# Hybrid transformer block with HGRN, attention and 32-expert mixture of experts

A Trainium2 kernel in raw Bass, and a series of changes to it. Each change is traced through the code, then its result is given.

The kernel normalises 512 rows, runs four recurrence heads and eight attention heads, adds the residual, and routes each row to four of 32 experts. In the front part PE fills the eight PSUM banks in turn, and `bank_full` and `bank_free` count each bank's fills and releases. In the expert part `sp` streams weight chunks through a ring of six, the scalar and vector engines split them into high and low parts, and PE multiplies. Pool gathers rows from `normed_dram` and adds each finished block into `acc_dram` with an accumulating indirect DMA, one at a time. A final loop of at most 16 trips handles overflow blocks, after which `sp` loads the sums for the last normalisation; semaphores with running counts order all of it.

## The inputs

The reference program's inputs, by name, type and shape:

~~~text
x: float32 [1, 512, 1024]
norm1_g: float32 [1, 1024]
w_in: float32 [1, 1024, 3584]
hgrn_lb_logits: float32 [2, 512]
hgrn_norm_g: float32 [1, 512]
attn_norm_g: float32 [1, 512]
w_out: float32 [1, 1024, 1024]
norm2_g: float32 [1, 1024]
router_w: float32 [1, 1024, 32]
router_b: float32 [1, 32]
w_up: float32 [1, 32, 1024, 2048]
b_up: float32 [1, 32, 2048]
w_down: float32 [1, 32, 1024, 1024]
b_down: float32 [1, 32, 1024]
final_norm_g: float32 [1024]
~~~

## The kernel

This version passes the check below. Parts that the changes do not touch are left out, as marked.

~~~python
from contextlib import ExitStack
import numpy as np
import concourse.bass as bass
from concourse import mybir
F32 = mybir.dt.float32
F32R = mybir.dt.float32r
I32 = mybir.dt.int32
ALU = mybir.AluOpType
ACT = mybir.ActivationFunctionType
AX = mybir.AxisListType
P = 128
SEQ = 512
TT = SEQ // P
D = 1024
DK = D // P
HALF = D // 2
HH = 4
AH = 8
DH = HALF // AH
CH = 32
NCH = SEQ // CH
NE = 32
TOPK = 4
NF = 2 * D
EPS = 1e-6
ALPHA = 1.702
LIMIT = 7.0
PATTERNS = ((128, 1), (512, 4), (2048, 16))
MAXX = 16
NEG = -1e30
RAW = 6
SPL = 4
UPC = DK
DNC = DK // 2
NC = UPC + DNC
# ... lines 36 to 63 left out
def hybrid_moe_block(nc, x, norm1_g, w_in, lb_logits, hgrn_g, attn_g, w_out, norm2_g, router_w,
# ... lines 65 to 69 left out
    normed_dram = nc.dram_tensor("normed_rows", (SEQ + P, D), F32, kind="Internal").ap()
    acc_dram = nc.dram_tensor("residual_rows", (SEQ + P, D), F32, kind="Internal").ap()
    ctx = ExitStack()
    with ctx:
        sems = {}
        def S(name):
            if name not in sems:
                sems[name] = ctx.enter_context(nc.semaphore(name))
            return sems[name]
        top = [16512]
        def at(name, shape, dt=F32):
            size = int(np.prod(shape[1:])) * 4
            t = nc.alloc_sbuf_tensor_at(name, shape, dt, offset=top[0])
            top[0] += -(-size // 32) * 32
            return t
        CW = max(b for _, b in where.values())
        C = at("shape_consts", [P, CW])
        def cst(name):
            a, b = where[name]
            return C[:, a:b]
# ... lines 90 to 97 left out
        X = at("x_rows", [P, TT, D])
        HT = at("h_T", [P, DK, SEQ])
        Wb = at("w_buf", [P, 2, DK, 512])
        fk0 = top[0]
        F = at("f_T", [P, HH, SEQ])
        K = at("k_T", [P, HH, SEQ])
        Q = at("q_T", [P, HH, SEQ])
        G = at("gate_T", [P, HH, SEQ])
        V = at("v_rows", [P, TT, HALF])
        AQ = at("aq_T", [P, 4, SEQ])
        AK = at("ak_T", [P, 4, SEQ])
        AV = at("av_rows", [P, TT, HALF])
        QE = at("q_mid", [P, 2, SEQ])
        KE = at("k_mid", [P, 2, SEQ])
        QB = at("q_start", [P, 2, SEQ])
        KD = at("k_end", [P, 2, SEQ])
        B = at("log_decay", [P, SEQ])
        DD = at("decay_to_mid", [P, SEQ])
        DE = at("decay_to_end", [P, SEQ])
        KDT = at("k_end_rows", [P, 2, TT, P])
        A = at("intra_T", [P, 2, TT, P])
        ST = at("states", [P, NCH, P])
        R = at("o_norm", [P, SEQ])
        RM = at("o_mean", [P, SEQ])
        RN = at("o_newton", [P, SEQ])
        SQ = at("o_sq", [P, SEQ])
        OA = at("attn_rows", [P, TT, HALF])
# ... lines 125 to 127 left out
        E = at("scores", [P, 2, 1280])
# ... lines 129 to 132 left out
        LG = nc.alloc_sbuf_tensor_at("router_work", [P, 12, TT * NE], F32, offset=fk0 + 4 * 8192)
        XN = nc.alloc_sbuf_tensor_at("x_scaled", [P, TT, D], F32, offset=fk0)
# ... lines 135 to 140 left out
        ZR = nc.alloc_sbuf_tensor_at("zero_rows", [P, D], F32, offset=fk0 + 7 * 8192)
# ... lines 142 to 146 left out
        XG = at("gathered", [P, D])
        xh = at("x_high", [P, DK, P], F32R)
        xl = at("x_low", [P, DK, P], F32R)
        GL = at("glu", [P, D])
        LN = at("lin", [P, D])
        SG = at("sig", [P, D])
        ah = at("a_high", [P, DK, P], F32R)
        al = at("a_low", [P, DK, P], F32R)
        Y = at("y_rows", [P, D])
        SEL = at("slot_sel", [P, TT, P])
        BSU = at("bias_sel_up", [64, P], F32R)
        BSD = at("bias_sel_down", [64, P], F32R)
        IDXG = at("gather_rows", [P, 1], I32)
        IDXS = at("scatter_rows", [P, 1], I32)
# ... lines 161 to 164 left out
        XF = nc.alloc_sbuf_tensor_at("final_rows", [P, TT, D], F32, offset=shared)
        GF = nc.alloc_sbuf_tensor_at("final_g_rows", [P, D], F32, offset=shared + 16384)
        YF = nc.alloc_sbuf_tensor_at("final_out", [P, TT, D], F32, offset=shared + 16384 + 4096)
        PS = ctx.enter_context(nc.psum_tensor("psum", [P, 8, 512], F32))
# ... lines 169 to 183 left out
        CNT = nc.alloc_sbuf_tensor_at("counts_i", [P, 64], I32, offset=top[0] + 1152)
# ... lines 185 to 188 left out
        def hgrn_head_jobs(h):
            return [("kdT", h), ("sc", h)] + [("kv", h, j) for j in range(4)]
# ... lines 191 to 206 left out
        bank_free = [S(f"bank_free{b}") for b in range(8)]
        def bank(*name):
            return PS[:, number[name] % 8, :]
        def full(eng, *name):
            n = number[name]
            eng.wait_ge(bank_full[n % 8], n // 8 + 1)
        def freed(eng, *name):
            n = number[name]
            eng.wait_ge(bank_free[n % 8], n // 8 + 1)
        def free_sem(*name):
            return bank_free[number[name] % 8]
        def full_sem(*name):
            return bank_full[number[name] % 8]
        GROUPS = {"f": 1, "g": 3, "q": 0, "v": 2, "aq": 4, "ak": 5, "av": 6}
        GORDER = ["f", "g", "q", "v", "aq", "ak", "av"]
        KB = {0: 0, 1: 512, 3: 896, 2: 1024}
        EOFF = [128 * i * (i + 1) // 2 for i in range(TT)]
        U = PS[:, 0:4, :]
        Yp = PS[:, 4:6, :]
        T = PS[:, 6:8, :].rearrange("p b (k m) -> p (b k) m", m=P)
        Tflat = PS[:, 6:8, :].rearrange("p b f -> p (b f)")
        Uflat = PS[:, 0:4, :].rearrange("p b (f two) -> p (b f) two", two=2)
        Yflat = PS[:, 4:6, :].rearrange("p b f -> p (b f)")
        raw_landed = [S(f"raw_landed{s}") for s in range(RAW)]
        wh_ready, wl_ready, chunk_used = S("wh_ready"), S("wl_ready"), S("chunk_used")
        t_full, t_free = S("t_full"), S("t_free")
        sel_ready, idxg_ready, idxs_ready = S("sel_ready"), S("idxg_ready"), S("idxs_ready")
        gathered, acc_added = S("gathered"), S("acc_added")
        xh_ready, ah_ready, bsu_ready, bsd_ready = S("xh_ready"), S("ah_ready"), S("bsu_ready"), S("bsd_ready")
        u_free, g_ready, sig_ready, a_ready = S("u_free"), S("g_ready"), S("sig_ready"), S("a_ready")
        y_ready = S("y_ready")
        class Chunks:
            def __init__(self, reg, mul, off):
                self.reg, self.mul, self.off = reg, mul, off
            def count(self, n, extra=0):
                return self.reg * self.mul + (self.off + n + extra)
            def slot(self, n, ring):
                return (self.off + n) % ring
            def turn(self, n, ring):
                return self.reg * (self.mul // ring) + (self.off + n) // ring
            def starts(self, n):
                return self.off + n if self.mul == 0 else NC + n
        CHUNKS = [("up", c) for c in range(UPC)] + [("down", c) for c in range(DNC)]
        FIRST = Chunks(0, 0, 0)
        END = Chunks(0, 0, UPC + NC * (NE - 1))
        def main_chunks(e):
            return Chunks(e, NC, UPC - NC)
        def over_chunks(j):
            return Chunks(j, NC, NC * NE)
        SEL0, X0, SEL1, SEL2, X1 = range(5)
        def use_a(e):
            return e * 3 + 5
        def use_sel(e):
            return e * 3 - 3
        def use_x(e):
            return e * 3 + 1
        OVER = 5 + 3 * (NE - 1) + 1
        block = ctx.enter_context(nc.Block())
        @block.sync
        def _(sp):
# ... lines 267 to 296 left out
            sp.wait_ge(S("zero_rows"), 1)
            sp.dma_start(acc_dram[SEQ:SEQ + P, :], ZR[:, :]).then_inc(S("rows_out"), 16)
            sp.dma_start(normed_dram[SEQ:SEQ + P, :], ZR[:, :]).then_inc(S("rows_out"), 16)
            for i in range(TT):
                for n in range(2):
                    freed(sp, "x2", i, n)
            sp.dma_start(accv, X[:, :, :]).then_inc(S("rows_out"), 16)
            sp.wait_ge(S("h2_rows"), TT)
            sp.dma_start(norv, H2[:, :, :]).then_inc(S("rows_out"), 16)
            sp.wait_ge(S("front_done"), 1)
            sp.wait_ge(S("rows_out"), 64)
            def step(q, e_up, e_down, chunks):
                for n, (kind, c) in enumerate(CHUNKS):
                    e = e_up if kind == "up" else e_down
                    if e is None:
                        continue
                    m = n if e_up is not None else n - UPC
                    if q.starts(m) >= RAW:
                        sp.wait_ge(wl_ready, q.count(m, 1 - RAW))
                    if kind == "up":
                        src = w_up[bass.ds(e, 1), c * P:(c + 1) * P, :].rearrange("e p n -> p (e n)")
                        dst = raw[:, q.slot(m, RAW), :]
                    else:
                        src = w_down[bass.ds(e, 1), 2 * c * P:2 * (c + 1) * P, :].rearrange("e (t p) n -> p (e t) n", p=P)
                        dst = raw[:, q.slot(m, RAW), :].rearrange("p (t n) -> p t n", t=2)
                    sp.dma_start(dst, src).then_inc(raw_landed[q.slot(m, RAW)], 16)
            step(FIRST, 0, None, CHUNKS)
            with sp.Fori(1, NE) as e:
                step(main_chunks(e), e, e - 1, CHUNKS)
            step(END, None, NE - 1, CHUNKS)
            sp.wait_ge(S("items_ready"), 1)
            nx = sp.value_load(CNT[0:1, 0:1], min_val=0, max_val=MAXX)
            with sp.Fori(0, MAXX) as j:
                with sp.If(nx > j):
                    ex = sp.value_load(CNT[0:1, bass.ds(j + MAXX, 1)], min_val=0, max_val=NE - 1)
                    step(over_chunks(j), ex, ex, CHUNKS)
            sp.wait_ge(acc_added, (nx + NE) * 16)
            sp.dma_start(GF[:, :], final_g.rearrange("(o d) -> o d", o=1).to_broadcast([P, D])).then_inc(S("gf_in"), 16)
            for i in range(TT):
                sp.dma_start(XF[:, i, :], accv[:, i, :]).then_inc(S(f"xf_in{i}"), 16)
            outv = out.rearrange("(t p) d -> p t d", p=P)
            for i in range(TT):
                sp.wait_ge(S("out_ready"), i + 1)
                sp.dma_start(outv[:, i, :], YF[:, i, :]).then_inc(S("stored"), 16)
            sp.wait_ge(S("stored"), 16 * TT)
        @block.gpsimd
        def _(pool):
            pool.memset(one_row[:, :], 1.0).then_inc(S("one_row"), 1)
            pool.wait_ge(S("attn_read"), AH)
            pool.memset(ZR[:, :], 0.0).then_inc(S("zero_rows"), 1)
            def gather(g, x_before):
                pool.wait_ge(idxg_ready, g + 1)
                if x_before is not None:
                    pool.wait_ge(t_full, x_before + 1)
                pool.indirect_dma_start(XG[:, :], None, normed_dram, bass.IndirectOffsetOnAxis(IDXG[:, 0:1], 0)
                                        ).then_inc(gathered, 16)
            def scatter(q):
                pool.wait_ge(y_ready, q + 1)
                pool.wait_ge(idxs_ready, q + 1)
                pool.wait_ge(acc_added, q * 16)
                pool.indirect_dma_start(acc_dram, bass.IndirectOffsetOnAxis(IDXS[:, 0:1], 0), Y[:, :], None,
                                        compute_op=ALU.add).then_inc(acc_added, 16)
            gather(0, None)
            gather(1, X0)
            gather(2, X1)
            gather(3, use_x(2))
            with pool.Fori(2, NE) as e:
                scatter(e - 2)
                gather(e + 2, use_x(e + 1))
            scatter(NE - 2)
            scatter(NE - 1)
            pool.wait_ge(S("items_ready"), 1)
            nx = pool.value_load(CNT[0:1, 0:1], min_val=0, max_val=MAXX)
            with pool.Fori(0, MAXX) as j:
                with pool.If(nx > j):
                    gather(j + NE + 2, None)
                    scatter(j + NE)
        def rsqrt_guess(act, r, mean):
            act.activation(r, mean, ACT.Ln).then_inc(S("rsqrt_ln"), 1)
            rsqrts[0] += 1
            act.wait_ge(S("rsqrt_ln"), rsqrts[0])
            act.activation(r, r, ACT.Exp, scale=-0.5).then_inc(S("rsqrt_guess"), 1)
        rsqrts = [0]
        def hgrn_exps(act, h):
            b = h % 2
            if h >= 2:
                full(act, "o", h - 2)
            act.wait_ge(S("decays"), 3 * h + 3)
            act.activation(QE[:, b, :], DD[:, :], ACT.Exp).then_inc(S("exps"), 1)
            act.activation(KE[:, b, :], DD[:, :], ACT.Exp, scale=-1.0).then_inc(S("exps"), 1)
            act.activation(KD[:, b, :], DE[:, :], ACT.Exp).then_inc(S("exps"), 1)
            act.activation(QB[:, b, :], B[:, :], ACT.Exp).then_inc(S("exps"), 1)
            act.activation(dec[:, NCH * b:NCH * (b + 1)], B[:, CH - 1::CH], ACT.Exp).then_inc(S("exps"), 1)
        @block.scalar
        def _(act):
            for i in range(TT):
                act.wait_ge(S(f"x_in{i}"), 16)
                if i:
                    act.wait_ge(S("ss1"), i)
                act.activation(junk[:, :], X[:, i, :], ACT.Square, accum_out=ss1[:, i:i + 1]).then_inc(S("ss1"), 1)
            act.wait_ge(S("mean_eps"), 1)
            rsqrt_guess(act, r1, ss1)
            for i in range(TT):
                act.wait_ge(S("r1"), 1)
                act.activation(XN[:, i, :], X[:, i, :], ACT.Copy, scale=r1[:, i:i + 1]).then_inc(S("xn"), 1)
            freed(act, "vec")
            for k in range(1, DK, 2):
                full(act, "hT", k)
                act.activation(HT[:, k, :], bank("hT", k), ACT.Copy, scale=g1c[:, k:k + 1]
                               ).then_inc(free_sem("hT", k), 1)
            act.wait_ge(S("lb_shifted"), 1)
            act.activation(lbe[:, :], lbe[:, :], ACT.Exp).then_inc(S("lb_exp"), 1)
            for h in range(HH):
                full(act, "f", h)
                act.activation(F[:, h, :], bank("f", h), ACT.Sigmoid).then_inc(free_sem("f", h), 1)
            for h in range(HH):
                full(act, "g", h)
                act.activation(G[:, h, :], bank("g", h), ACT.Sigmoid).then_inc(S("g_sig"), 1)
            for h in range(HH):
                full(act, "q", h)
                act.activation(Q[:, h, :], bank("q", h), ACT.Copy).then_inc(free_sem("q", h), 1)
            for h in range(HH):
                act.wait_ge(S("f_ready"), h + 1)
                act.activation(F[:, h, :], F[:, h, :], ACT.Ln).then_inc(S("log_f"), 1)
            for g, buf in (("v", V), ("aq", AQ), ("ak", AK), ("av", AV)):
                for j in range(4):
                    full(act, g, j)
                    act.activation(buf[:, j, :], bank(g, j), ACT.Copy).then_inc(free_sem(g, j), 1)
                    if (g, j) == ("v", 3):
                        hgrn_exps(act, 0)
            def end_rows(h):
                full(act, "kdT", h)
                act.activation(KDT[:, h % 2, :, :], bank("kdT", h).rearrange("p (t m) -> p t m", m=P), ACT.Copy
                               ).then_inc(free_sem("kdT", h), 1)
            end_rows(0)
            for h in range(HH):
# ... lines 433 to 436 left out
                if h:
                    full(act, "ss", h - 1)
                act.activation(SQ[:, :], bank("o", h), ACT.Square).then_inc(S("o_sq"), 1)
                freed(act, "ss", h)
                rsqrt_guess(act, R[:, :], RM[:, :])
            for h in range(AH):
# ... lines 443 to 447 left out
                for c in range(3):
# ... lines 449 to 454 left out
                    act.activation(PTs[:, h % 2, lo:hi], bank("pt", h, c)[:, 0:hi - lo], ACT.Copy
                                   ).then_inc(free_sem("pt", h, c), 1)
            act.wait_ge(S("mean_eps"), 2)
            rsqrt_guess(act, ra, ssa)
            for j in range(4):
                full(act, "oT", j)
                act.activation(HT[:, 4 + j, :], bank("oT", j), ACT.Copy, scale=agc[:, j:j + 1]
                               ).then_inc(free_sem("oT", j), 1)
            for i in range(TT):
                for n in range(2):
                    freed(act, "x2", i, n)
                if i:
                    act.wait_ge(S("ss2"), i)
# ... lines 468 to 470 left out
            for k in range(1, DK, 2):
                full(act, "h2T", k)
                act.activation(HT[:, k, :], bank("h2T", k), ACT.Copy).then_inc(free_sem("h2T", k), 1)
            act.wait_ge(S("lg_shifted"), 1)
            act.activation(LG[:, 1, :], LG[:, 1, :], ACT.Exp).then_inc(S("lg_exp"), 1)
            def cast(q, n, m):
                act.wait_ge(raw_landed[q.slot(m, RAW)], (q.turn(m, RAW) + 1) * 16)
                if q.starts(m) >= SPL:
                    act.wait_ge(chunk_used, q.count(m, 1 - SPL))
                act.activation(wh[:, q.slot(m, SPL), :], raw[:, q.slot(m, RAW), :], ACT.Copy).then_inc(wh_ready, 1)
            def x_high(e, use):
                act.wait_ge(t_full, use + 1)
                act.activation(xh[:, :, :].rearrange("p k m -> p (k m)"), Tflat, ACT.Copy).then_inc(xh_ready, 1)
            def a_high(q, use):
                act.wait_ge(t_full, use + 1)
                act.activation(ah[:, :, :].rearrange("p k m -> p (k m)"), Tflat, ACT.Copy).then_inc(ah_ready, 1)
            def sigmoid(q):
                act.wait_ge(g_ready, q + 1)
                act.activation(SG[:, :], GL[:, :], ACT.Sigmoid, scale=ALPHA).then_inc(sig_ready, 1)
            def gated(q, column, down_chunks_end):
                act.wait_ge(chunk_used, down_chunks_end)
                act.wait_ge(acc_added, q * 16)
                act.activation(Y[:, :], Yflat, ACT.Copy, scale=slot_t[:, bass.ds(column, 1), 1:2].rearrange("p a b -> p (a b)")
                               ).then_inc(y_ready, 1)
            def step(e, q, up, down, y):
                for n in range(NC):
                    if (n < UPC and up) or (n >= UPC and down):
                        cast(q, n, n if up else n - UPC)
                    if n == 0 and y:
                        gated(e - 2, e - 2, q.count(0, 0))
                    if n == 3 and down:
                        a_high(e - 1, use_a(e - 1))
                    if n == 9 and up:
                        sigmoid(e)
                    if n == 10 and up:
                        x_high(e + 1, use_x(e + 1) if down else X1)
# ... lines 507 to 517 left out
            act.wait_ge(S("items_ready"), 1)
            nx = act.value_load(CNT[0:1, 0:1], min_val=0, max_val=MAXX)
            with act.Fori(0, MAXX) as j:
                with act.If(nx > j):
# ... lines 522 to 530 left out
            for i in range(TT):
                act.wait_ge(S(f"xf_in{i}"), 16)
                act.activation(YF[:, i, :], XF[:, i, :], ACT.Square, accum_out=ss1[:, i:i + 1]).then_inc(S("ssf"), 1)
            act.wait_ge(S("mean_eps"), 4)
            rsqrt_guess(act, r1, ss1)
        @block.vector
        def _(dve):
            link_count = [0]
            def link(ins):
                link_count[0] += 1
                ins.then_inc(S("dve_link"), 1)
                dve.wait_ge(S("dve_link"), link_count[0])
            def mean_eps(dst, src, n):
                dve.tensor_scalar(dst, src, 1.0 / n, EPS, ALU.mult, ALU.add).then_inc(S("mean_eps"), 1)
            guesses = [0]
            def refined(r, mean, tmp):
                guesses[0] += 1
                dve.wait_ge(S("rsqrt_guess"), guesses[0])
                link(dve.tensor_tensor(tmp, r, r, ALU.mult))
                link(dve.scalar_tensor_tensor(tmp, tmp, -0.5, mean, ALU.mult, ALU.mult))
                return dve.scalar_tensor_tensor(r, tmp, 1.5, r, ALU.add, ALU.mult)
            def spread(col, n):
                return col.unsqueeze(2).broadcast_to([P, col.shape[1], n])
            dve.wait_ge(S("ss1"), TT)
            mean_eps(ss1, ss1, D)
            refined(r1, ss1, rtmp[:, 0:TT]).then_inc(S("r1"), 1)
            full(dve, "vec")
            dve.tensor_copy(vec_T, bank("vec")[:, 0:24]).then_inc(free_sem("vec"), 1)
            freed(dve, "vec")
            for k in range(0, DK, 2):
                full(dve, "hT", k)
                dve.tensor_scalar(HT[:, k, :], bank("hT", k), g1c[:, k:k + 1], None, ALU.mult
                                  ).then_inc(free_sem("hT", k), 1)
            link(dve.tensor_tensor(lbm, lbc[:, 0:4], lbc[:, 4:8], ALU.max))
            link(dve.tensor_tensor(lbe[:, 0:4], lbc[:, 0:4], lbm, ALU.subtract))
            dve.tensor_tensor(lbe[:, 4:8], lbc[:, 4:8], lbm, ALU.subtract).then_inc(S("lb_shifted"), 1)
            dve.wait_ge(S("lb_exp"), 1)
            link(dve.tensor_tensor(lbz, lbe[:, 0:4], lbe[:, 4:8], ALU.add))
# ... lines 569 to 571 left out
            for h in range(HH):
                freed(dve, "f", h)
                link(dve.tensor_scalar(F[:, h, :], F[:, h, :], oml[:, h:h + 1], lb[:, h:h + 1], ALU.mult, ALU.add))
                dve.tensor_scalar(K[:, h, :], F[:, h, :], -1.0, 1.0, ALU.mult, ALU.add).then_inc(S("f_ready"), 1)
            for h in range(HH):
                dve.wait_ge(S("g_sig"), h + 1)
                dve.scalar_tensor_tensor(G[:, h, :], G[:, h, :], hgc[:, h:h + 1], bank("g", h), ALU.mult, ALU.mult
                                         ).then_inc(free_sem("g", h), 1)
            def chunked(ap):
                return ap.rearrange("p (c s) -> p c s", s=CH)
# ... lines 582 to 594 left out
            def scaled(h):
                b = h % 2
                dve.wait_ge(S("exps"), 5 * h + 5)
                if h == 0:
                    freed(dve, "q", 3)
                for buf, by in ((QE, Q), (KE, K), (KD, K), (QB, Q)):
                    dve.tensor_tensor(buf[:, b, :], buf[:, b, :], by[:, h, :], ALU.mult).then_inc(S("qk_scaled"), 1)
            decays(0)
            scaled(0)
            for h in range(HH):
                b = h % 2
                full(dve, "sc", h)
                dve.scalar_tensor_tensor(A[:, b, :, :], bank("sc", h).rearrange("p (t m) -> p t m", m=P), 3e38,
                                         cst("chunk_causal").unsqueeze(1).broadcast_to([P, TT, P]), ALU.min, ALU.mult
                                         ).then_inc(free_sem("sc", h), 1)
                if h + 1 < HH:
                    decays(h + 1)
# ... lines 612 to 618 left out
                for c in range(1, NCH):
# ... lines 620 to 625 left out
                    if c >= NCH - 4:
                        last = {NCH - 4: 3, NCH - 3: 0, NCH - 2: 1, NCH - 1: 2}[c]
                        ins.then_inc(free_sem("kv", h, last), 1)
                        if c < NCH - 1:
                            freed(dve, "kv", h, last)
                    else:
                        link(ins)
                full(dve, "ss", h)
                dve.tensor_scalar(RM[:, :], bank("ss", h), 1.0 / P, EPS, ALU.mult, ALU.add).then_inc(free_sem("ss", h), 1)
                freed(dve, "ss", h)
                link(refined(R[:, :], RM[:, :], RN[:, :]))
                link(dve.tensor_tensor(R[:, :], R[:, :], G[:, h, :], ALU.mult))
                dve.tensor_tensor(HT[:, h, :], bank("o", h), R[:, :], ALU.mult).then_inc(free_sem("o", h), 1)
            def masked_max(h):
                for i in range(TT):
                    full(dve, "qk", h, i)
                    n = TT * (h % 2) + i
                    if h >= 2:
                        full(dve, "pt", h - 2, 2)
                    dve.tensor_tensor_reduce(E[:, h % 2, EOFF[i]:EOFF[i] + P * (i + 1)], bank("qk", h, i)[:, 0:P * (i + 1)],
                                             cst("pairs")[:, (TT - 1 - i) * P:], 1.0, -3e38, ALU.add, ALU.max,
                                             mx[:, n:n + 1]).then_inc(free_sem("qk", h, i), 1)
                    freed(dve, "qk", h, i)
                    dve.tensor_scalar(nmx[:, n:n + 1], mx[:, n:n + 1], -DH ** -0.5, None, ALU.mult
                                      ).then_inc(S("neg_max"), 1)
            masked_max(0)
            for h in range(AH):
# ... lines 653 to 655 left out
                if h >= 2:
                    full(dve, "pv", h - 2)
                dve.tensor_copy(PTs[:, h % 2, 512:1024], bank("pt", h, 1)).then_inc(free_sem("pt", h, 1), 1)
                dve.wait_ge(S("probs"), TT * (h + 1))
                b = TT * (h % 2)
                link(dve.reciprocal(rden[:, b:b + TT], den[:, b:b + TT]))
                full(dve, "pv", h)
                dve.tensor_tensor(OA[:, :, h * DH:(h + 1) * DH], bank("pv", h)[:, 0:TT * DH].rearrange("p (t d) -> p t d", d=DH),
                                  spread(rden[:, b:b + TT], DH), ALU.mult).then_inc(free_sem("pv", h), 1)
                freed(dve, "pv", h)
                oh = OA[:, :, h * DH:(h + 1) * DH]
# ... lines 667 to 677 left out
            for i in range(TT):
                for n in range(2):
                    full(dve, "x2", i, n)
                    dve.tensor_tensor(X[:, i, n * 512:(n + 1) * 512], X[:, i, n * 512:(n + 1) * 512], bank("x2", i, n), ALU.add
                                      ).then_inc(free_sem("x2", i, n), 1)
            dve.wait_ge(S("ss2"), TT)
            mean_eps(ss2, ss2, D)
# ... lines 685 to 689 left out
            for k in range(0, DK, 2):
                full(dve, "h2T", k)
                dve.tensor_copy(HT[:, k, :], bank("h2T", k)).then_inc(free_sem("h2T", k), 1)
            def lgv(n):
                return LG[:, n, :].rearrange("p (t e) -> p t e", e=NE)
# ... lines 695 to 748 left out
            dve.wait_ge(S("items_ready"), 1)
            dve.wait_ge(S("rows_out"), 64)
            full(dve, "pos")
            dve.tensor_copy(CNT[:, 2:3], last[:, NE - 1:NE]).then_inc(S("front_done"), 1)
            def make_sel(col, offset=None):
                for i in range(TT):
                    p_col = pos_t[:, i, bass.ds(col, 1)]
                    if offset is None:
                        ins = dve.tensor_scalar(SEL[:, i, :], cst("iota"), p_col, None, ALU.is_equal)
                    else:
                        ins = dve.tensor_scalar(SEL[:, i, :], cst("iota"), p_col, offset, ALU.subtract, ALU.is_equal)
                    ins.then_inc(sel_ready, 1)
            def slot_rows(g, use, col, before=True):
                dve.wait_ge(t_full, use + 1)
                if before:
                    dve.wait_ge(gathered, g * 16)
                dve.tensor_tensor(IDXG[:, 0:1], Tflat[:, 0:1], cst("dump_row")[:, 0:1], ALU.add).then_inc(idxg_ready, 1)
                dve.tensor_tensor(slot_t[:, bass.ds(col, 1), :].rearrange("p a b -> p (a b)"), Tflat[:, 0:2], cst("dump_row"), ALU.add
                                  ).then_inc(t_free, 1)
            def split(q, m):
                dve.wait_ge(wh_ready, q.count(m, 1))
                dve.tensor_tensor(wl[:, q.slot(m, SPL), :], raw[:, q.slot(m, RAW), :],
                                  wh[:, q.slot(m, SPL), :].bitcast(F32), ALU.subtract).then_inc(wl_ready, 1)
            def x_low(g, use):
                dve.wait_ge(xh_ready, g + 1)
                dve.tensor_tensor(xl[:, :, :].rearrange("p k m -> p (k m)"), Tflat,
                                  xh[:, :, :].rearrange("p k m -> p (k m)").bitcast(F32), ALU.subtract).then_inc(t_free, 1)
            def a_low(q):
                dve.wait_ge(ah_ready, q + 1)
                dve.tensor_tensor(al[:, :, :].rearrange("p k m -> p (k m)"), Tflat,
                                  ah[:, :, :].rearrange("p k m -> p (k m)").bitcast(F32), ALU.subtract).then_inc(t_free, 1)
            def bias_row(buf, col, done):
                dve.tensor_scalar(buf[:, :], ones[0:64, :], cst("expert_row")[0:64, bass.ds(col, 1)], None, ALU.mult
                                  ).then_inc(done, 1)
            def scatter_rows(q, col):
                dve.wait_ge(acc_added, q * 16)
                dve.tensor_copy(IDXS[:, 0:1], slot_t[:, bass.ds(col, 1), 0:1].rearrange("p a b -> p (a b)")).then_inc(idxs_ready, 1)
            def clamp(q, up_chunks_end):
                dve.wait_ge(chunk_used, up_chunks_end)
                dve.tensor_scalar(GL[:, :], Uflat[:, :, 0], LIMIT, None, ALU.min).then_inc(g_ready, 1)
                dve.tensor_scalar(LN[:, :], Uflat[:, :, 1], LIMIT, -LIMIT, ALU.min, ALU.max).then_inc(u_free, 1)
            def swiglu(q):
                dve.wait_ge(sig_ready, q + 1)
                dve.wait_ge(u_free, q + 1)
                dve.scalar_tensor_tensor(LN[:, :], LN[:, :], 1.0, GL[:, :], ALU.add, ALU.mult).then_inc(S("lin_glu"), 1)
                dve.wait_ge(S("lin_glu"), q + 1)
                dve.tensor_tensor(GL[:, :], LN[:, :], SG[:, :], ALU.mult).then_inc(a_ready, 1)
            def step(e, q, up, down, y):
                for n in range(NC):
                    if (n < UPC and up) or (n >= UPC and down):
                        split(q, n if up else n - UPC)
                    if n == 0 and y:
                        scatter_rows(e - 2, e - 2)
                    if n == 2 and up:
                        make_sel(e + 2)
                    if n == 3 and down:
                        a_low(e - 1)
                        bias_row(BSD, e - 1, bsd_ready)
                    if n == 6 and up:
                        slot_rows(e + 2, use_sel(e + 2) if down else SEL2, e + 2)
                    if n == 9 and up:
                        clamp(e, q.count(UPC - 1, 1))
                        bias_row(BSU, e + 1, bsu_ready)
                    if n == 10 and up:
                        x_low(e + 1, None)
                    if n == 11 and up:
                        swiglu(e)
            make_sel(0)
            slot_rows(0, SEL0, 0, before=False)
            bias_row(BSU, 0, bsu_ready)
            make_sel(1)
            x_low(0, X0)
            slot_rows(1, SEL1, 1)
            step(0, FIRST, True, False, False)
            step(1, Chunks(0, 0, UPC), True, True, False)
            with dve.Fori(2, NE) as e:
                step(e, main_chunks(e), True, True, True)
            scatter_rows(NE - 2, NE - 2)
            a_low(NE - 1)
            bias_row(BSD, NE - 1, bsd_ready)
            for n in range(UPC, NC):
                split(END, n - UPC)
            scatter_rows(NE - 1, NE - 1)
            nx = dve.value_load(CNT[0:1, 0:1], min_val=0, max_val=MAXX)
            with dve.Fori(0, MAXX) as j:
                with dve.If(nx > j):
                    ex = dve.value_load(CNT[0:1, bass.ds(j + MAXX, 1)], min_val=0, max_val=NE - 1)
                    q = over_chunks(j)
                    dve.wait_ge(acc_added, (j + NE) * 16)
                    make_sel(ex, block_off[:, bass.ds(j, 1)])
                    slot_rows(j + NE + 2, j * 3 + OVER, 0)
                    bias_row(BSU, ex, bsu_ready)
                    bias_row(BSD, ex, bsd_ready)
                    x_low(j + NE + 1, None)
                    for n in range(UPC):
                        split(q, n)
                    clamp(j + NE, q.count(UPC - 1, 1))
                    swiglu(j + NE)
# ... lines 847 to 850 left out
            dve.wait_ge(S("ssf"), TT)
            mean_eps(ss1, ss1, D)
            link(refined(r1, ss1, rtmp[:, 0:TT]))
            dve.wait_ge(S("gf_in"), 16)
            for i in range(TT):
# ... lines 856 to 858 left out
        def _(pe):
            def begin(*name):
                n = number[name]
                if n >= 8:
                    pe.wait_ge(bank_free[n % 8], n // 8)
                return bank(*name)
            def blocks(*name):
                return begin(*name).rearrange("p (t m) -> p t m", m=P)
            pe.wait_ge(S("c_in"), 16)
            pe.wait_ge(S("vec_in"), 64)
            pe.transpose(begin("vec")[:, 0:24], vec_rows[:, :], ident[0:24, 0:24]).then_inc(full_sem("vec"), 1)
            for k in range(DK):
                o = blocks("hT", k)
# ... lines 872 to 932 left out
            def attn_scores(h):
                if h == 0:
                    for j in range(4):
                        freed(pe, "aq", j)
                        freed(pe, "ak", j)
                        freed(pe, "av", j)
                r = slice(DH * (h % 2), DH * (h % 2) + DH)
                for i in range(TT):
                    ins = pe.matmul(begin("qk", h, i)[:, 0:(i + 1) * P], AQ[r, h // 2, i * P:(i + 1) * P],
                                    AK[r, h // 2, 0:(i + 1) * P], start=True, stop=True)
                    ins.then_inc(full_sem("qk", h, i), 1)
# ... lines 944 to 1009 left out
            def select(g, use, col):
                pe.wait_ge(sel_ready, g * TT + TT)
                pe.wait_ge(t_free, use)
                for i in range(TT):
                    ins = pe.matmul(Tflat[:, 0:2], SEL[:, i, :], vals_t[:, i, bass.ds(col, 1), :].rearrange("p a b -> p (a b)"),
                                    start=(i == 0), stop=(i == TT - 1))
                ins.then_inc(t_full, 1)
            def x_transposed(g, use):
                pe.wait_ge(gathered, (g + 1) * 16)
                pe.wait_ge(t_free, use)
                for k in range(DK):
                    ins = pe.transpose(T[:, k, :], XG[:, k * P:(k + 1) * P], ident)
                ins.then_inc(t_full, 1)
            def a_transposed(q, use):
                pe.wait_ge(a_ready, q + 1)
                pe.wait_ge(t_free, use)
                for k in range(DK):
                    ins = pe.transpose(T[:, k, :], GL[:, k * P:(k + 1) * P], ident)
                ins.then_inc(t_full, 1)
            def products(o, high, low, w_high, w_low, width, last):
                for x_part, w_part in ((low, w_high), (high, w_high), (high, w_low)):
                    for j in range(width // 512):
                        ins = pe.matmul(o[:, j, :], x_part, w_part[:, j * 512:(j + 1) * 512], start=False,
                                        stop=(last and x_part is high and w_part is w_low))
                return ins
            def up(ordinal, q, bias_ordinal, x_use):
                pe.wait_ge(bsu_ready, bias_ordinal + 1)
                pe.wait_ge(t_free, x_use + 1)
                pe.wait_ge(u_free, ordinal)
                for j in range(4):
                    pe.matmul(U[:, j, :], BSU[:, :], bias_hl[:, j * 512:(j + 1) * 512], start=True, stop=False)
            def up_chunk(q, m, c, last=False):
                pe.wait_ge(wl_ready, q.count(m, 1))
                s = q.slot(m, SPL)
                return products(U, xh[:, c, :], xl[:, c, :], wh[:, s, :], wl[:, s, :], NF, last)
            def down(ordinal, a_use):
                pe.wait_ge(bsd_ready, ordinal + 1)
                pe.wait_ge(t_free, a_use + 1)
                pe.wait_ge(y_ready, ordinal)
                for j in range(2):
                    pe.matmul(Yp[:, j, :], BSD[:, :], bias_hl[:, NF + j * 512:NF + (j + 1) * 512], start=True, stop=False)
            def down_chunk(q, m, c, last=False):
                pe.wait_ge(wl_ready, q.count(m, 1))
                s = q.slot(m, SPL)
                for t in range(2):
                    k = 2 * c + t
                    ins = products(Yp, ah[:, k, :], al[:, k, :], wh[:, s, t * D:(t + 1) * D], wl[:, s, t * D:(t + 1) * D],
                                   D, last and t == 1)
                return ins
            def step(e, q, has_up, has_down):
                if has_up:
                    up(e, q, e, use_x(e) if not isinstance(e, int) or e > 1 else (X0, X1)[e])
                    for c in range(UPC):
                        ins = up_chunk(q, c, c, c == UPC - 1)
                        ins.then_inc(chunk_used, 1)
                        if c == 1 and has_down:
                            a_transposed(e - 1, use_a(e - 1))
                        if c == 4:
                            select(e + 2, use_sel(e + 2) if has_down else SEL2, e + 2)
                else:
                    a_transposed(e - 1, use_a(e - 1))
                if has_down:
                    down(e - 1, use_a(e - 1))
                for c in range(DNC):
                    if has_down:
                        ins = down_chunk(q, (UPC if has_up else 0) + c, c, c == DNC - 1)
                        ins.then_inc(chunk_used, 1)
                    if c == 0 and has_up:
                        x_transposed(e + 1, use_x(e + 1) if has_down else X1)
# ... lines 1079 to 1101 left out
def kernel(**inputs):
# ... lines 1103 to 1110 left out
    args = [nc.dram_tensor(name, a.shape, mybir.dt.from_np(a.dtype), kind="ExternalInput").ap() for name, a in arrays.items()]
    out = nc.dram_tensor("out", (1, SEQ, D), F32, kind="ExternalOutput").ap()
# ... lines 1113 to 1116 left out
~~~

## The check

Each version is built for the chip and then run in the instruction-level simulator with its race detector on. The run must end, and the outputs must be finite and agree with the reference within bounds. A version can fail by a data race (a PSUM bank conflict among them), a semaphore race, a deadlock, NaN or inf, wrong values, a read of memory that it has not written, or a refusal by the build. The simulator fills memory that was never written with NaN and refuses most reads of bytes that still belong to an earlier tile.

## Change 1, to the kernel above

~~~diff
--- before.py
+++ after.py
@@ -231,7 +231,7 @@
         wh_ready, wl_ready, chunk_used = S("wh_ready"), S("wl_ready"), S("chunk_used")
         t_full, t_free = S("t_full"), S("t_free")
         sel_ready, idxg_ready, idxs_ready = S("sel_ready"), S("idxg_ready"), S("idxs_ready")
-        gathered, acc_added = S("gathered"), S("acc_added")
+        gathered, acc_added, blocks_added = S("gathered"), S("acc_added"), S("blocks_added")
         xh_ready, ah_ready, bsu_ready, bsd_ready = S("xh_ready"), S("ah_ready"), S("bsu_ready"), S("bsd_ready")
         u_free, g_ready, sig_ready, a_ready = S("u_free"), S("g_ready"), S("sig_ready"), S("a_ready")
         y_ready = S("y_ready")
@@ -330,7 +330,7 @@
                 with sp.If(nx > j):
                     ex = sp.value_load(CNT[0:1, bass.ds(j + MAXX, 1)], min_val=0, max_val=NE - 1)
                     step(over_chunks(j), ex, ex, CHUNKS)
-            sp.wait_ge(acc_added, (nx + NE) * 16)
+            sp.wait_ge(blocks_added, nx + (NE + 1))
             sp.dma_start(GF[:, :], final_g.rearrange("(o d) -> o d", o=1).to_broadcast([P, D])).then_inc(S("gf_in"), 16)
             for i in range(TT):
                 sp.dma_start(XF[:, i, :], accv[:, i, :]).then_inc(S(f"xf_in{i}"), 16)
@@ -353,9 +353,12 @@
             def scatter(q):
                 pool.wait_ge(y_ready, q + 1)
                 pool.wait_ge(idxs_ready, q + 1)
-                pool.wait_ge(acc_added, q * 16)
                 pool.indirect_dma_start(acc_dram, bass.IndirectOffsetOnAxis(IDXS[:, 0:1], 0), Y[:, :], None,
                                         compute_op=ALU.add).then_inc(acc_added, 16)
+                pool.wait_ge(acc_added, (q + 1) * 16)
+                pool.sem_inc(blocks_added, 1)
+            pool.wait_ge(S("rows_out"), 64)
+            pool.sem_inc(blocks_added, 1)
             gather(0, None)
             gather(1, X0)
             gather(2, X1)
@@ -489,7 +492,7 @@
                 act.activation(SG[:, :], GL[:, :], ACT.Sigmoid, scale=ALPHA).then_inc(sig_ready, 1)
             def gated(q, column, down_chunks_end):
                 act.wait_ge(chunk_used, down_chunks_end)
-                act.wait_ge(acc_added, q * 16)
+                act.wait_ge(blocks_added, q + 1)
                 act.activation(Y[:, :], Yflat, ACT.Copy, scale=slot_t[:, bass.ds(column, 1), 1:2].rearrange("p a b -> p (a b)")
                                ).then_inc(y_ready, 1)
             def step(e, q, up, down, y):
@@ -781,7 +784,7 @@
                 dve.tensor_scalar(buf[:, :], ones[0:64, :], cst("expert_row")[0:64, bass.ds(col, 1)], None, ALU.mult
                                   ).then_inc(done, 1)
             def scatter_rows(q, col):
-                dve.wait_ge(acc_added, q * 16)
+                dve.wait_ge(blocks_added, q + 1)
                 dve.tensor_copy(IDXS[:, 0:1], slot_t[:, bass.ds(col, 1), 0:1].rearrange("p a b -> p (a b)")).then_inc(idxs_ready, 1)
             def clamp(q, up_chunks_end):
                 dve.wait_ge(chunk_used, up_chunks_end)
@@ -834,7 +837,7 @@
                 with dve.If(nx > j):
                     ex = dve.value_load(CNT[0:1, bass.ds(j + MAXX, 1)], min_val=0, max_val=NE - 1)
                     q = over_chunks(j)
-                    dve.wait_ge(acc_added, (j + NE) * 16)
+                    dve.wait_ge(blocks_added, j + NE + 1)
                     make_sel(ex, block_off[:, bass.ds(j, 1)])
                     slot_rows(j + NE + 2, j * 3 + OVER, 0)
                     bias_row(BSU, ex, bsu_ready)
@@ -1035,7 +1038,8 @@
             def up(ordinal, q, bias_ordinal, x_use):
                 pe.wait_ge(bsu_ready, bias_ordinal + 1)
                 pe.wait_ge(t_free, x_use + 1)
-                pe.wait_ge(u_free, ordinal)
+                if not isinstance(ordinal, int) or ordinal:
+                    pe.wait_ge(u_free, ordinal)
                 for j in range(4):
                     pe.matmul(U[:, j, :], BSU[:, :], bias_hl[:, j * 512:(j + 1) * 512], start=True, stop=False)
             def up_chunk(q, m, c, last=False):
@@ -1045,7 +1049,8 @@
             def down(ordinal, a_use):
                 pe.wait_ge(bsd_ready, ordinal + 1)
                 pe.wait_ge(t_free, a_use + 1)
-                pe.wait_ge(y_ready, ordinal)
+                if not isinstance(ordinal, int) or ordinal:
+                    pe.wait_ge(y_ready, ordinal)
                 for j in range(2):
                     pe.matmul(Yp[:, j, :], BSD[:, :], bias_hl[:, NF + j * 512:NF + (j + 1) * 512], start=True, stop=False)
             def down_chunk(q, m, c, last=False):
~~~

Pool now waits for each scatter's completion on `acc_added`, signals `blocks_added` (also once after `rows_out`), and the `sp`, `gated`, `scatter_rows` and overflow waits move to that semaphore, while `up` and `down` skip waits for a literal zero. Two things are to be checked: whether every `blocks_added` threshold matches the increments its scatters supply, and whether successive accumulating DMAs into `acc_dram` stay ordered.

Pool adds 1 to `blocks_added` after `pool.wait_ge(S("rows_out"), 64)`, and `scatter(q)` adds 1 after `pool.wait_ge(acc_added, (q + 1) * 16)`. Once scatters 0 to q - 1 have landed the count is q + 1, which is the threshold in `gated` and `scatter_rows`. The overflow wait `j + NE + 1` stands for scatters 0 to j + NE - 1, and `nx + (NE + 1)` on `sp` for all NE + nx of them. `rows_out` gets four stores of 16 from `sp`, and the memset behind `zero_rows` stands earlier on Pool, so the first increment arrives.

Each accumulating DMA adds 16 to `acc_added`, and scatter q + 1 stands on Pool behind the completion wait of scatter q. The Trainium skill's page "DMA: Bandwidth & Descriptors" states that only the full 16 means all data has landed. At most one accumulating DMA into `acc_dram` is therefore in flight.

A semaphore is never below 0, so the waits that `up` and `down` now skip ordered nothing.

Verdict: it passes the check.

Result: the version passed the check.

## Change 2, to the kernel above

~~~diff
--- before.py
+++ after.py
@@ -399,7 +399,7 @@
             for i in range(TT):
                 act.wait_ge(S("r1"), 1)
                 act.activation(XN[:, i, :], X[:, i, :], ACT.Copy, scale=r1[:, i:i + 1]).then_inc(S("xn"), 1)
-            freed(act, "vec")
+            act.wait_ge(S("vec_T"), 1)
             for k in range(1, DK, 2):
                 full(act, "hT", k)
                 act.activation(HT[:, k, :], bank("hT", k), ACT.Copy, scale=g1c[:, k:k + 1]
@@ -555,8 +555,8 @@
             mean_eps(ss1, ss1, D)
             refined(r1, ss1, rtmp[:, 0:TT]).then_inc(S("r1"), 1)
             full(dve, "vec")
-            dve.tensor_copy(vec_T, bank("vec")[:, 0:24]).then_inc(free_sem("vec"), 1)
-            freed(dve, "vec")
+            dve.tensor_copy(vec_T, bank("vec")[:, 0:24]).then_inc(S("vec_T"), 1)
+            dve.wait_ge(S("vec_T"), 1)
             for k in range(0, DK, 2):
                 full(dve, "hT", k)
                 dve.tensor_scalar(HT[:, k, :], bank("hT", k), g1c[:, k:k + 1], None, ALU.mult
~~~

The copy into `vec_T` now increments a semaphore named `vec_T` instead of `free_sem("vec")`, and the scalar and vector engines wait on that semaphore before using `g1c`. Two things are to be checked: whether both engines read `g1c` only after the copy has landed, and whether the `bank_free` count of that bank meets every later `begin` and `freed` wait on it.

The copy adds 1 to `S("vec_T")`. The scalar engine waits for 1 before its odd `hT` blocks and the vector engine before its even ones. One increment, attached to the copy itself, meets both waits, so neither engine reads `g1c` early.

PE begins `vec` first and the eight `hT` blocks next. There are eight banks, taken by `number[name] % 8`, so the ninth name, `hT` 7, returns to the bank of `vec`. There `begin` runs `pe.wait_ge(bank_free[n % 8], n // 8)` with n = 8, which asks for 1. The only earlier tenant is `vec`, and its release now goes elsewhere, so the count is 0.

The next increment of that bank would follow the scalar engine's copy of `hT` 7. That copy waits in `full` for a second fill, which PE cannot start. The scalar engine thus never reaches the `ACT.Exp` that posts `lb_exp`, and the vector engine, done with its even blocks, stops at `dve.wait_ge(S("lb_exp"), 1)`. The kernel deadlocks.

Verdict: it deadlocks.

Result: the version deadlocked.

~~~text
DeadlockException: Deadlock detected!
simulate(): machine quiescent with 22 timeline(s) still parked — deadlock:
  core 0 I-1223: parked on SemWait { wait: SyncWait { sync_type: semaphore, id: 175, ant_name: Some("lb_exp"), wait_mode: sem_ge_imm, wait_value: Some(1), wait_reg: None }, receive_overhead_ns: 7 }
  core 0 I-1225: parked on DeviceAcquire { device: Engine { engine: DVE, component: WAIT_STAGE }, role: OTHER, parts: DeviceParts { mask: 65535, mode: 0 } }
  core 0 I-1227: parked on DeviceAcquire { device: Engine { engine: DVE, component: WAIT_STAGE }, role: OTHER, parts: DeviceParts { mask: 65535, mode: 0 } }
  core 0 I-1229: parked on DeviceAcquire { device: Engine { engine: DVE, component: WAIT_STAGE }, role: OTHER, parts: DeviceParts { mask: 65535, mode: 0 } }
[cut]
~~~

## Change 3, on top of change 1

~~~diff
--- before.py
+++ after.py
@@ -330,7 +330,7 @@
                 with sp.If(nx > j):
                     ex = sp.value_load(CNT[0:1, bass.ds(j + MAXX, 1)], min_val=0, max_val=NE - 1)
                     step(over_chunks(j), ex, ex, CHUNKS)
-            sp.wait_ge(blocks_added, nx + (NE + 1))
+            sp.wait_ge(acc_added, (nx + NE) * 16)
             sp.dma_start(GF[:, :], final_g.rearrange("(o d) -> o d", o=1).to_broadcast([P, D])).then_inc(S("gf_in"), 16)
             for i in range(TT):
                 sp.dma_start(XF[:, i, :], accv[:, i, :]).then_inc(S(f"xf_in{i}"), 16)
@@ -492,7 +492,7 @@
                 act.activation(SG[:, :], GL[:, :], ACT.Sigmoid, scale=ALPHA).then_inc(sig_ready, 1)
             def gated(q, column, down_chunks_end):
                 act.wait_ge(chunk_used, down_chunks_end)
-                act.wait_ge(blocks_added, q + 1)
+                act.wait_ge(acc_added, q * 16)
                 act.activation(Y[:, :], Yflat, ACT.Copy, scale=slot_t[:, bass.ds(column, 1), 1:2].rearrange("p a b -> p (a b)")
                                ).then_inc(y_ready, 1)
             def step(e, q, up, down, y):
@@ -1049,8 +1049,7 @@
             def down(ordinal, a_use):
                 pe.wait_ge(bsd_ready, ordinal + 1)
                 pe.wait_ge(t_free, a_use + 1)
-                if not isinstance(ordinal, int) or ordinal:
-                    pe.wait_ge(y_ready, ordinal)
+                pe.wait_ge(y_ready, ordinal)
                 for j in range(2):
                     pe.matmul(Yp[:, j, :], BSD[:, :], bias_hl[:, NF + j * 512:NF + (j + 1) * 512], start=True, stop=False)
             def down_chunk(q, m, c, last=False):
~~~

The final wait on `sp` and the wait in `gated` go from `blocks_added` to the matching `acc_added` counts, and `down` waits on `y_ready` for every ordinal. Two things are to be checked: whether `gated` overwrites `Y` only after the previous scatter has read it, and whether the loads into `XF` start only after all `nx + NE` scatters into `acc_dram` have landed.

`gated(q, ...)` on the scalar engine writes `Y`, and the DMA of `scatter(q)` reads it. Scatter q is issued only after `y_ready` reaches q + 1, which `gated(q, ...)` itself posts. At `act.wait_ge(acc_added, q * 16)` the count thus holds 16 from each of scatters 0 to q - 1 and nothing else. They have landed, so their reads of `Y` are over; for q = 0 there is none.

`down` asks for `y_ready` at its ordinal, and 0 holds at once. In step e, `gated(e - 2, ...)` needs `chunk_used` at 12e - 4. PE has posted that many by the end of step e - 1, before it meets `down(e - 1, ...)`, so no circle forms.

Pool's loop issues scatters 0 to 29, two lines add 30 and 31, and `pool.If(nx > j)` admits nx more. The total is (nx + 32) · 16, exactly the threshold on `sp`. The `XF` loads stand behind that wait, so they read rows whose sums have all landed.

Verdict: it passes the check.

Result: the version passed the check.

## Change 4, to the kernel above

~~~diff
--- before.py
+++ after.py
@@ -391,15 +391,13 @@
         def _(act):
             for i in range(TT):
                 act.wait_ge(S(f"x_in{i}"), 16)
-                if i:
-                    act.wait_ge(S("ss1"), i)
                 act.activation(junk[:, :], X[:, i, :], ACT.Square, accum_out=ss1[:, i:i + 1]).then_inc(S("ss1"), 1)
             act.wait_ge(S("mean_eps"), 1)
             rsqrt_guess(act, r1, ss1)
             for i in range(TT):
                 act.wait_ge(S("r1"), 1)
                 act.activation(XN[:, i, :], X[:, i, :], ACT.Copy, scale=r1[:, i:i + 1]).then_inc(S("xn"), 1)
-            freed(act, "vec")
+            act.wait_ge(S("vec_T"), 1)
             for k in range(1, DK, 2):
                 full(act, "hT", k)
                 act.activation(HT[:, k, :], bank("hT", k), ACT.Copy, scale=g1c[:, k:k + 1]
@@ -555,8 +553,8 @@
             mean_eps(ss1, ss1, D)
             refined(r1, ss1, rtmp[:, 0:TT]).then_inc(S("r1"), 1)
             full(dve, "vec")
-            dve.tensor_copy(vec_T, bank("vec")[:, 0:24]).then_inc(free_sem("vec"), 1)
-            freed(dve, "vec")
+            dve.tensor_copy(vec_T, bank("vec")[:, 0:24]).then_inc(S("vec_T"), 1)
+            dve.wait_ge(S("vec_T"), 1)
             for k in range(0, DK, 2):
                 full(dve, "hT", k)
                 dve.tensor_scalar(HT[:, k, :], bank("hT", k), g1c[:, k:k + 1], None, ALU.mult
@@ -817,8 +815,8 @@
             slot_rows(0, SEL0, 0, before=False)
             bias_row(BSU, 0, bsu_ready)
             make_sel(1)
+            slot_rows(1, SEL1, 1)
             x_low(0, X0)
-            slot_rows(1, SEL1, 1)
             step(0, FIRST, True, False, False)
             step(1, Chunks(0, 0, UPC), True, True, False)
             with dve.Fori(2, NE) as e:
~~~

The `ss1` waits between the scalar engine's first squares are dropped, semaphore `vec_T` replaces `free_sem("vec")` for the copy and its waiters, and `slot_rows(1, SEL1, 1)` moves ahead of `x_low(0, X0)`. Two things are to be checked: whether the `bank_free` count of the `vec` bank meets every later wait, and whether `t_full` and `t_free` let `SEL1` be served in the new order.

`begin` waits for one `bank_free` increment per earlier tenant of a bank. The copy out of `vec` now signals `S("vec_T")`, so `hT` 7, the ninth name on eight banks, lacks its release and PE would stop there. `slot_rows(1, SEL1, 1)` wants `t_full` at 3, PE fills use 2 only with `t_free` at 2, and the second `t_free` comes from `x_low(0, X0)`, now behind it. Both places fail as standstills, after the scalar engine's opening squares.

Those four squares all write the whole of `junk[:, :]`. With `act.wait_ge(S("ss1"), i)` gone, square 1 waits only for `x_in1`, a load's semaphore that says nothing about square 0. The Trainium skill's page "ScalarE: Activation LUTs" measures back-to-back ACTIVATEs overlapping by about 93 ns, so issue order does not complete the first write.

Two writes of the same bytes have nothing between them, a data race on `junk` at the second square. Each sum goes to its own `ss1` column, so the bytes written twice are those of `junk`.

Verdict: it fails with a data race.

Result: the version failed with a data race.

~~~text
RaceCondition: Single-core race (core 0)
WRITE(x_sq_89) without proper synchronization with prior op WRITE(x_sq_89) which is Activation instruction #1, but this WRITE is only synchronized with Activation instructions through #0.
Prior Instruction I-560 : ACT Activation wait:S[x_in0]>=16 out=[dt.float32@x_sq_89_set:[[1024, 128], [1, 1024]], dt.float32@small_55_set+24:[[256, 128], [1, 1]]] in=[dt.float32@x_rows_56_set:[[4096, 128], [1, 1024]], 0, 1, 0] func=ActivationFunctionType.Square  update:S[ss1]++1
Current Instruction I-562 : ACT Activation wait:S[x_in1]>=16 out=[dt.float32@x_sq_89_set:[[1024, 128], [1, 1024]], dt.float32@small_55_set+25:[[256, 128], [1, 1]]] in=[dt.float32@x_rows_56_set+1024:[[4096, 128], [1, 1024]], 0, 1, 0] func=ActivationFunctionType.Square  update:S[ss1]++1
~~~
